# A change to a kernel

A Trainium2 kernel in raw Bass. Each change is traced through the code before it is run; then its result is given, and at the end why.

## The inputs

From the reference program:

~~~python
D_MODEL = 1024
BATCH = 1
SEQ = 1024
DEPTH = 2
CHUNK = 64
N_MIXERS = 3
HEAD_DIM = 64
ROPE_THETA = 10000.0
NORM_EPS = 1e-6
SWA_HEADS = D_MODEL // HEAD_DIM
SWA_KV_HEADS = SWA_HEADS // 8
SWA_GROUP = SWA_HEADS // SWA_KV_HEADS
SWA_WINDOW = 128
SWA_WINDOW_CHUNKS = SWA_WINDOW // CHUNK
SWA_KEYS = SWA_WINDOW_CHUNKS * CHUNK
SWA_Q_WIDTH = SWA_HEADS * HEAD_DIM
SWA_KV_WIDTH = SWA_KV_HEADS * HEAD_DIM
GMLP_BLOCK = 128
GMLP_WIDTH = 2 * D_MODEL
GMLP_GROUPS = 8
GMLP_GROUP_WIDTH = GMLP_WIDTH // GMLP_GROUPS
SB_HEADS = D_MODEL // HEAD_DIM
SB_BLOCK = 128
MLP_HIDDEN = 4 * D_MODEL
N_SWA_LAYERS = (DEPTH + N_MIXERS - 1) // N_MIXERS
N_GMLP_LAYERS = (DEPTH + N_MIXERS - 2) // N_MIXERS
N_SB_LAYERS = (DEPTH + N_MIXERS - 3) // N_MIXERS
MAX_POS_OFFSET = 4096
kernel_name = 'hybrid_chunk_causal_swa_gmlp_stickbreaking_trunk'
~~~

The reference program's inputs, by name, type and shape:

~~~text
x: float32 [1, 1024, 1024]
c: float32 [1, 1024]
positions: int32 [1, 1024]
norm1_gain: float32 [2, 1024]
norm2_gain: float32 [2, 1024]
mod_w: float32 [2, 1024, 6144]
mod_b: float32 [2, 6144]
swa_w_qkv: float32 [1, 1024, 1280]
swa_q_gain: float32 [1, 64]
swa_k_gain: float32 [1, 64]
swa_sinks: float32 [1, 16]
swa_w_o: float32 [1, 1024, 1024]
gmlp_w_uv: float32 [1, 1024, 4096]
gmlp_v_gain: float32 [1, 2048]
gmlp_w_s: float32 [1, 8, 128, 128]
gmlp_s_bias: float32 [1, 8, 128]
gmlp_w_o: float32 [1, 2048, 1024]
sb_w_qkv: float32 [0, 1024, 3072]
sb_w_o: float32 [0, 1024, 1024]
mlp_w1: float32 [2, 1024, 4096]
mlp_w2: float32 [2, 4096, 1024]
~~~

## The kernel

This version passes the check below. Parts that the changes do not touch are left out, as marked.

~~~python
import concourse.bass as bass
from concourse import mybir
from contextlib import ExitStack
D = 1024
S = 1024
P = 128
KC = D // P
HALF = 512
HEADS, KV, HD = 16, 2, 64
GROUP = HEADS // KV
CHUNK = 64
NCH = S // CHUNK
PAD = CHUNK
HIDDEN = 4 * D
MLP_GROUPS = HIDDEN // D
GWIDTH = 2 * D
VCH = GWIDTH // P
EPS = 1e-6
MAGIC = 12582912.0
TWO_PI_1 = 6.28125
TWO_PI_2 = 0.0019350051879882812
TWO_PI_3 = 3.019915981956753e-07
# ... lines 23 to 30 stand in the diff
U_MLP[1] = U_GU + 2 * 2 * KC
UNITS = U_MLP[1] + 2 * KC * MLP_GROUPS
SHIFT1, SCALE1, GATE1, SHIFT2, SCALE2, GATE2 = range(6)
PARTS = 12
def build(nc, x_in, c_in, pos_in, weights, mod_w, cols, mats, ws_in, bias_in, q_dram, v_dram, out):
    f32, f32r, i32 = mybir.dt.float32, mybir.dt.float32r, mybir.dt.int32
    ALU = mybir.AluOpType
    ACT = mybir.ActivationFunctionType
    X = mybir.AxisListType.X
    ctx = ExitStack()
    with ctx:
        def sb(name, shape, dt=f32, where=ctx):
            return where.enter_context(nc.sbuf_tensor(name, shape, dt))
# ... lines 44 to 62 left out
        h_hi = sb("h_hi", [P, KC, S], f32r)
        h_lo = sb("h_lo", [P, KC, S], f32r)
        with ExitStack() as attn:
            kf = sb("kf", [HD, KV, PAD + S], f32, attn)
            vt = sb("vt", [P, PAD + S], f32, attn)
            v_s = sb("v_s", [P, NCH, P], f32, attn)
            with ExitStack() as rope:
                cos = sb("cos", [P, S], f32, rope)
                sin = sb("sin", [P, S], f32, rope)
                qa = sb("qa", [P, 2, S], f32, rope)
                qb = sb("qb", [P, 2, S], f32, rope)
                oa = sb("oa", [P, 2, S], f32, rope)
# ... lines 75 to 92 left out
        mod_acc = sb("mod_acc", [P, S])
        tmp = sb("tmp", [P, 2, S])
        mod_t = sb("mod_t", [P, 2, S])
        sumsq = mod_t[:, 1, :]
        pp = [ctx.enter_context(nc.psum_tensor(f"pp{i}", [P, S], f32)) for i in range(4)]
        ngain = lambda n: colt[:, KC * n:KC * n + KC]
        mod_b = lambda part: colt[:, 4 * KC + KC * part:4 * KC + KC * part + KC]
        o = 4 * KC + PARTS * KC
        qgain_a, qgain_b, kgain = (colt[:, o + i:o + i + 1] for i in range(3))
        inv_freq = colt[:, o + 3:o + 4]
# ... lines 103 to 105 left out
        sel_q = colt[:, sink0 + 8:sink0 + 12]
        sel_k = colt[:, sink0 + 12:sink0 + 14]
        raw_in = [sem("raw_in0"), sem("raw_in1")]
        hi_done, lo_done = sem("hi_done"), sem("lo_done")
        gemm = sem("gemm")
        evac = [sem("evac0"), sem("evac1")]
# ... lines 112 to 114 left out
        pos_s = sem("pos_s")
        dv = sem("dv")
        cexp, angle, trig = sem("cexp"), sem("angle"), sem("trig")
        mt_in = [sem("mt_in0"), sem("mt_in1")]
        mt_used = sem("mt_used")
# ... lines 120 to 125 left out
        q_sq, q_sum, q_ss, q_sd = sem("q_sq"), sem("q_sum"), sem("q_ss"), sem("q_sd")
        q_rc, q_rb, q_bc, q_cs = sem("q_rc"), sem("q_rb"), sem("q_bc"), sem("q_cs")
        k_normed, k_swap, k_roped, kf_in = sem("k_normed"), sem("k_swap"), sem("k_roped"), sem("kf_in")
        q_roped, q_out = sem("q_roped"), sem("q_out")
        pads = sem("pads")
# ... lines 131 to 155 left out
        def _(sp):
            sp.dma_start(cond[:, 0, :], c_in).then_inc(c_ld, 16)
            sp.dma_start(colt[:, :], cols).then_inc(const_in, 16)
            sp.dma_start(ones[:, :], mats[:, 1, :]).then_inc(const_in, 16)
            sp.dma_start(ident[:, :], mats[:, 0, :]).then_inc(const_in, 16)
            sp.dma_start(qa[:, 0, :].bitcast(i32), pos_in).then_inc(pos_s, 16)
            for i in range(4):
                sp.dma_start(x[:, 2 * i:2 * i + 2, :], x_in[:, 2 * i:2 * i + 2, :]).then_inc(x_ld[i], 16)
            for q in range(2 * KC):
                if q == KC:
                    for s in range(2):
                        sp.dma_start(w_raw[:, s, :, :], weights[s]).then_inc(raw_in[s], 16)
                sp.dma_start(mod_first[:, q, :], mod_w[q]).then_inc(mf_in[q], 16)
            def load_block(pair, s):
                sp.wait_ge(lo_done, pair * 2 + (s - 1))
                sp.dma_start(w_raw[:, s, :, :], weights[pair * 2 + s]).then_inc(raw_in[s], 16)
            def save_q(j):
                sp.wait_ge(q_roped, j + 1)
                for i in range(4):
# ... lines 175 to 196 stand in the diff
                for g in range(KV):
                    load_q(n * 2 + g, n, g)
            with sp.Fori(7, UNITS // 2) as pair:
                for s in range(2):
                    load_block(pair, s)
            for n in range(KC):
                sp.wait_ge(evac[n % 2], (UNITS - KC + n) // 2 + 1)
                sp.dma_start(out[n], x[:, n, :]).then_inc(saved, 16)
            sp.wait_ge(saved, 16 * KC)
        @block.gpsimd
        def _(pool):
            def split_lo(pair, s):
                pool.wait_ge(hi_done, pair * 2 + (s + 1))
                nc.gpsimd.tensor_tensor(out=w_lo[:, s, :, :], in0=w_raw[:, s, :, :],
                                        in1=w_hi[:, s, :, :].bitcast(f32), op=ALU.subtract).then_inc(lo_done, 1)
            nc.gpsimd.memset(kf[:, :, 0:PAD], 0.0).then_inc(pads, 1)
            nc.gpsimd.memset(vt[:, 0:PAD], 0.0).then_inc(pads, 1)
            pool.wait_ge(pads, 2)
            with pool.Fori(0, U_WO // 2 + 1) as pair:
                for s in range(2):
                    split_lo(pair, s)
            def normalise(t, g):
                pool.wait_ge(p_sum, t + 1)
                nc.gpsimd.tensor_tensor(out=pr[:, g, :, 0:P], in0=pr[:, g, :, 0:P],
                                        in1=small[:, g, 3, :].unsqueeze(2).to_broadcast([P, 4, P]),
                                        op=ALU.mult).then_inc(p_norm, 1)
            with pool.Fori(0, NCH) as n:
                for g in range(KV):
                    normalise(n * 2 + g, g)
            with pool.Fori(U_WO // 2 + 1, UNITS // 2) as pair:
# ... lines 227 to 229 left out
        def _(act):
            def split_hi(pair, s):
                act.wait_ge(raw_in[s], pair * 16 + 16)
                if not static(pair) or pair:
                    act.wait_ge(gemm, pair * 2 + (s - 1))
                nc.scalar.activation(w_hi[:, s, :, :], w_raw[:, s, :, :], ACT.Copy).then_inc(hi_done, 1)
            def load_mod(q, slot):
                if not static(q) or q >= 2:
                    act.wait_ge(mt_used, q - 1)
                late = 0 if static(q) and q < RING_MLP else 2 * KC
                act.dma_start(mod_t[:, slot, :], mod_w[q + (2 * KC + late)]).then_inc(mt_in[slot], 16)
            def square(k, s):
                nc.scalar.activation(tmp[:, s, :], x[:, bass.ds(k, 1), :].rearrange("p a s -> p (a s)"),
                                     ACT.Square).then_inc(sq_done, 1)
            def norm(n):
# ... lines 245 to 247 left out
                nc.scalar.activation(tmp[:, 1, :].rearrange("p (b m) -> p b m", m=P),
                                     inv[:, 0:KC].unsqueeze(2).to_broadcast([P, KC, P]), ACT.Copy).then_inc(rb_done, 1)
                act.wait_ge(mod_done, 3 * n + 2)
                with act.Fori(0, KC) as k:
                    for half in range(2):
                        cs = slice(HALF * half, HALF * half + HALF)
                        act.wait_ge(t_done, k * 2 + (H_N * n + half + 1))
                        nc.scalar.activation(h_hi[:, bass.ds(k, 1), cs].rearrange("p a s -> p (a s)"), pp[3][:, cs],
                                             ACT.Identity, bias=mod[:, 3 * n, bass.ds(k, 1)]).then_inc(nh_done, 1)
            act.wait_ge(c_ld, 16)
            nc.scalar.activation(cond[:, 1, :], cond[:, 0, :], ACT.Exp, scale=-1.0).then_inc(cexp, 1)
            for k in range(KC):
                if k % 2 == 0:
                    act.wait_ge(x_ld[k // 2], 16)
# ... lines 262 to 279 stand in the diff
                                               inv[:, 0:heads * KC].rearrange("p (b h) -> p b h", h=heads)
                                               .unsqueeze(3).to_broadcast([P, KC, heads, HD // 2]), ACT.Copy)
# ... lines 282 to 338 stand in the diff
                    act.wait_ge(pv_mm, t - 1)
                nc.scalar.activation(pt[:, g, :], pp[1][:, HALF * g:HALF * g + HALF], ACT.Copy).then_inc(p_cp, 1)
            def out_high(t, n, g):
                act.wait_ge(pv_mm, t + 1)
                rows = slice(64 * g, 64 * g + 64)
                nc.scalar.activation(h_hi[rows, :, bass.ds(n * CHUNK, CHUNK)],
                                     pp[2][rows, HALF * g:HALF * g + HALF].rearrange("p (h t) -> p h t", t=CHUNK),
                                     ACT.Copy).then_inc(o_hi, 1)
            def exps(t, g):
                act.wait_ge(p_sub, t + 1)
                nc.scalar.activation(pr[:, g, :, :], pr[:, g, :, :], ACT.Exp, scale=HD ** -0.5).then_inc(p_exp, 1)
            def window(t, n, e):
                if not static(t) or t >= 4:
                    act.wait_ge(pv_mm, t - 2)
                nc.scalar.activation(v_w[:, e, :], v_s[:, bass.ds(n, 1), :].rearrange("p a c -> p (a c)"),
                                     ACT.Copy).then_inc(vw, 1)
# ... lines 355 to 367 left out
            with act.Fori(1, NCH // 2 - 1) as m:
# ... lines 369 to 372 left out
            def residual(pair0, first=0, count=4, split=True):
                with act.Fori(first, first + count) as i:
                    for s in range(2):
                        if split:
                            act.wait_ge(gemm, (i + pair0) * 2 + (s + 1))
                            split_hi(i + (pair0 + 1), s)
                        act.wait_ge(evac[s], i + (pair0 + 1))
                        square(i * 2 + s, s)
            act.wait_ge(o_lo, 2 * NCH)
            for part in range(2):
                act.dma_start(mod_late[:, KC * part:KC * part + KC, :],
                              mod_w[4 * KC + KC * part:4 * KC + KC * part + KC].rearrange("q p s -> p q s")).then_inc(late_in[part], 16)
            residual(U_WO // 2)
            norm(1)
            def mlp(layer):
                pair0 = U_MLP[layer] // 2
                c0 = KC * MLP_GROUPS * layer
                def group(g, last=False):
                    with act.Fori(0, 4) as i:
                        for s in range(2):
                            c = g * KC + i * 2 + s
                            pair = g * 8 + i + pair0
                            if layer == 0:
                                act.wait_ge(ss_done, g * KC + 2 * KC)
                                load_mod(c + RING_MLP, s)
                            act.wait_ge(gemm, pair * 2 + (s + 1))
                            act.wait_ge(hid, c + (HID_MLP[layer] - 1))
                            nc.scalar.activation(tmp[:, s, :], pp[s][:, :], ACT.Relu).then_inc(relu, 1)
                            split_hi(pair + 1, s)
                            act.wait_ge(evac[s], pair + 1)
                            nc.scalar.activation(hid_hi[:, bass.ds(i * 2 + s, 1), :].rearrange("p a s -> p (a s)"),
                                                 tmp[:, s, :], ACT.Copy).then_inc(hd_hi, 1)
# ... lines 405 to 409 left out
                with act.Fori(0, MLP_GROUPS - layer) as g:
# ... lines 411 to 415 left out
            def v_unit(i, s):
                c = i * 2 + s
                load_mod(c + RING_GV, s)
                act.wait_ge(gemm, c + (U_GV + 1))
                split_hi(i + (U_GV // 2 + 1), s)
                if not static(c) or c >= 2:
                    act.wait_ge(vtr_mm, c - 1)
                nc.scalar.activation(tmp[:, s, :], pp[s][:, :], ACT.Gelu).then_inc(evac[s], 1)
            def v_copy(c, s, before):
# ... lines 425 to 427 left out
                nc.scalar.activation(v_out[:, s, :], pp[2][:, :], ACT.Copy).then_inc(v_copied, 1)
# ... lines 429 to 437 left out
            with act.Fori(2, VCH // 2) as i:
# ... lines 439 to 448 left out
            with act.Fori(0, 2) as kb:
# ... lines 450 to 455 left out
                with act.Fori(0, 4) as i:
                    for s in range(2):
# ... lines 458 to 461 left out
                        act.wait_ge(gemm, pair * 2 + (s + 1))
                        split_hi(pair + 1, s)
                        act.wait_ge(hid, c + HID_G)
                        nc.scalar.activation(u_t[:, :], pp[s][:, :], ACT.Gelu).then_inc(evac[s], 1)
                        act.wait_ge(t_mul, c + 1)
                        nc.scalar.activation(hid_hi[:, bass.ds(i * 2 + s, 1), :].rearrange("p a s -> p (a s)"),
                                             pp[2][:, :], ACT.Copy).then_inc(t_hi, 1)
# ... lines 469 to 472 left out
        def _(dve):
            chain = [0]
            def own(ins):
                chain[0] += 1
                ins.then_inc(dv, 1)
                dve.wait_ge(dv, chain[0])
            V = nc.vector
            def add_square(idx, s, first=False):
                dve.wait_ge(sq_done, idx + 1)
                dve.wait_ge(ss_done, idx) if not static(idx) or idx else None
                V.tensor_tensor(out=sumsq, in0=sumsq, in1=tmp[:, s, :], op=ALU.add).then_inc(ss_done, 1)
            def scale_add(tile, k, counter):
                V.scalar_tensor_tensor(out=mod_acc[:, :], in0=tile, scalar=cond[:, 2, bass.ds(k, 1)],
                                       in1=mod_acc[:, :], op0=ALU.mult, op1=ALU.add).then_inc(counter, 1)
            def mod_step(q, k, slot, loads):
                dve.wait_ge(mt_in[slot], loads * 16)
                if not static(q) or q:
                    dve.wait_ge(mt_used, q)
                scale_add(mod_t[:, slot, :], k, mt_used)
            def mod_part(part):
                dve.wait_ge(mod_mm, part + 1)
                V.tensor_tensor(out=mod[:, bass.ds(part, 1), :].rearrange("p a k -> p (a k)"),
                                in0=pp[3][:, HALF:HALF + KC], in1=colt[:, bass.ds(part * KC + 4 * KC, KC)],
                                op=ALU.add).then_inc(mod_done, 1)
                V.memset(mod_acc[:, :], 0.0).then_inc(acc_zero, 1)
                dve.wait_ge(acc_zero, part + 2)
# ... lines 499 to 501 left out
            def norm(n):
                dve.wait_ge(mod_done, 3 * n + 2)
                own(V.scalar_tensor_tensor(out=amp[:, n, :], in0=mod[:, 3 * n + 1, :], scalar=1.0,
                                           in1=colt[:, KC * n:KC * n + KC], op0=ALU.add, op1=ALU.mult))
                dve.wait_ge(bc_done, n + 1)
                def scaled(k, half):
                    cs = slice(HALF * half, HALF * half + HALF)
                    V.scalar_tensor_tensor(out=pp[3][:, cs], in0=x[:, bass.ds(k, 1), cs].rearrange("p a s -> p (a s)"),
                                           scalar=amp[:, n, bass.ds(k, 1)], in1=pp[2][:, cs],
                                           op0=ALU.mult, op1=ALU.mult).then_inc(t_done, 1)
                def low(k, half):
                    cs = slice(HALF * half, HALF * half + HALF)
                    dve.wait_ge(nh_done, k * 2 + (H_N * n + half + 1))
                    V.scalar_tensor_tensor(out=h_lo[:, bass.ds(k, 1), cs].rearrange("p a s -> p (a s)"),
                                           in0=pp[3][:, cs], scalar=mod[:, 3 * n, bass.ds(k, 1)],
                                           in1=h_hi[:, bass.ds(k, 1), cs].rearrange("p a s -> p (a s)").bitcast(f32),
                                           op0=ALU.add, op1=ALU.subtract).then_inc(h_done, 1)
                scaled(0, 0)
                scaled(0, 1)
                with dve.Fori(0, KC - 1) as k:
                    for half in range(2):
                        low(k, half)
                        dve.wait_ge(h_done, k * 2 + (H_N * n + half + 1))
                        scaled(k + 1, half)
                low(KC - 1, 0)
                low(KC - 1, 1)
            V.memset(vscale[:, 0, :], 0.0).then_inc(hid, 1)
            V.memset(vscale[:, 1, :], 0.0).then_inc(hid, 1)
            own(V.memset(sumsq, 0.0))
            V.memset(mod_acc[:, :], 0.0).then_inc(acc_zero, 1)
            dve.wait_ge(cexp, 1)
# ... lines 533 to 552 stand in the diff
            for part in range(2):
                dve.wait_ge(acc_zero, part + 1)
                for k in range(KC):
                    q = part * KC + k
                    dve.wait_ge(mf_in[q], 16)
                    if q:
                        dve.wait_ge(mf_used, q)
# ... lines 560 to 566 stand in the diff
                    q = mod_q[0]
# ... lines 568 to 602 stand in the diff
                                               op0=ALU.mult, op1=ALU.mult))
                turn(oa, qa, qgain_a, 0)
                turn(ob, qb, qgain_b, 1)
                own(V.tensor_tensor(out=oa[:, slot, :], in0=oa[:, slot, :], in1=ob[:, slot, :], op=ALU.subtract))
                turn(qb, qb, qgain_b, 0)
# ... lines 608 to 613 stand in the diff
                if not static(t) or t >= 2:
                    dve.wait_ge(p_norm, t - 1)
                V.tensor_reduce(out=small[:, g, 2, :], in_=pr[:, g, :, :], axis=X, op=ALU.add).then_inc(p_tot, 1)
                dve.wait_ge(p_tot, t + 1)
                V.reciprocal(small[:, g, 3, :], small[:, g, 2, :]).then_inc(p_sum, 1)
            def maxima(t, g):
                lo = PAD if static(t) and t < 2 else 0
                sc = pp[0][:, HALF * g:HALF * g + HALF].rearrange("p (r k) -> p r k", k=P)
                dve.wait_ge(sc_mm, t + 1)
                if not static(t) or t >= 2:
                    dve.wait_ge(p_tr, t - 1)
                V.tensor_reduce(out=small[:, g, 0, :], in_=sc[:, :, lo:], axis=X, op=ALU.max).then_inc(p_max, 1)
                dve.wait_ge(p_max, t * 2 + 1)
# ... lines 627 to 631 left out
                V.tensor_tensor(out=pr[:, g, :, P:P + 1], in0=sink8[:, 4 * g:4 * g + 4].unsqueeze(2),
                                in1=small[:, g, 1, :].unsqueeze(2), op=ALU.subtract)
                V.tensor_tensor(out=pr[:, g, :, lo:P], in0=sc[:, :, lo:],
                                in1=small[:, g, 1, :].unsqueeze(2).to_broadcast([P, 4, P - lo]),
                                op=ALU.subtract).then_inc(p_sub, 1)
            def out_low(t, n, g):
                rows = slice(64 * g, 64 * g + 64)
                cs = bass.ds(n * CHUNK, CHUNK)
                dve.wait_ge(o_hi, t + 1)
                V.tensor_tensor(out=h_lo[rows, :, cs],
                                in0=pp[2][rows, HALF * g:HALF * g + HALF].rearrange("p (h t) -> p h t", t=CHUNK),
                                in1=h_hi[rows, :, cs].bitcast(f32), op=ALU.subtract).then_inc(o_lo, 1)
# ... lines 644 to 654 left out
            with dve.Fori(1, NCH // 2 - 1) as m:
# ... lines 656 to 659 left out
            def residual(pair0, n0, gate, first=0, count=4, late=None, zeroed=None):
                with dve.Fori(first, first + count) as i:
                    for s in range(2):
                        xn = x[:, bass.ds(i * 2 + s, 1), :].rearrange("p a s -> p (a s)")
                        dve.wait_ge(gemm, (i + pair0) * 2 + (s + 1))
                        V.scalar_tensor_tensor(out=xn, in0=pp[s][:, :], scalar=mod[:, gate, bass.ds(i * 2 + s, 1)],
                                               in1=xn, op0=ALU.mult, op1=ALU.add).then_inc(evac[s], 1)
# ... lines 667 to 674 left out
            own(V.memset(sumsq, 0.0))
            for late in range(2):
                dve.wait_ge(late_in[late], 16)
                residual(U_WO // 2, X_WO, GATE1, 2 * late, 2, late)
                mod_part(4 + late)
            deviations(1)
            norm(1)
            def mlp(layer):
                pair0 = U_MLP[layer] // 2
                c0 = KC * MLP_GROUPS * layer
                with dve.Fori(0, MLP_GROUPS) as g:
                    with dve.Fori(0, 4) as i:
                        for s in range(2):
# ... lines 688 to 691 left out
                            V.scalar_tensor_tensor(out=tmp[:, s, :], in0=pp[s][:, :], scalar=0.0, in1=tmp[:, s, :],
                                                   op0=ALU.max, op1=ALU.mult).then_inc(evac[s], 1)
                            dve.wait_ge(hd_hi, c + (c0 + 1))
                            V.tensor_tensor(out=hid_lo[:, bass.ds(i * 2 + s, 1), :].rearrange("p a s -> p (a s)"),
                                            in0=tmp[:, s, :],
                                            in1=hid_hi[:, bass.ds(i * 2 + s, 1), :].rearrange("p a s -> p (a s)").bitcast(f32),
                                            op=ALU.subtract).then_inc(hid, 1)
                    if layer == 0:
                        mod_part(g + 6)
# ... lines 701 to 706 left out
            for half in range(2):
                with dve.Fori(4 * half, 4 * half + 4) as i:
# ... lines 709 to 716 left out
                mod_part(10 + half)
# ... lines 718 to 722 left out
            own(V.reciprocal(vscale[:, 0, :], vscale[:, 0, :]))
            V.scalar_tensor_tensor(out=vscale[:, 1, :], in0=vmean[:, :, 0], scalar=-1.0, in1=vscale[:, 0, :],
                                   op0=ALU.mult, op1=ALU.mult).then_inc(v_sc, 1)
            dve.wait_ge(v_sc, 1)
            V.memset(ws[64:128, :, 0:64], 0.0).then_inc(wsz, 1)
            with dve.Fori(0, 2) as kb:
                with dve.Fori(0, 4) as i:
                    for s in range(2):
# ... lines 731 to 733 left out
                        for b in range(KC):
                            ins = V.tensor_scalar(vf[:, s, b, :], vf[:, s, b, :], vscale[:, 0, b:b + 1],
                                                  vscale[:, 1, b:b + 1], ALU.mult, ALU.add)
# ... lines 737 to 739 left out
                        V.scalar_tensor_tensor(out=mixed, in0=mixed, scalar=colt[:, bass.ds(c + vgain0, 1)],
                                               in1=bias[:, bass.ds(i, 1), :].to_broadcast([P, KC, P]),
                                               op0=ALU.mult, op1=ALU.add).then_inc(s_gain, 1)
                        dve.wait_ge(s_gain, c + 1)
                        dve.wait_ge(evac[s], pair + 1)
                        V.tensor_tensor(out=pp[2][:, :], in0=pp[2][:, :], in1=u_t[:, :], op=ALU.mult).then_inc(t_mul, 1)
                        dve.wait_ge(t_hi, c + 1)
                        V.tensor_tensor(out=hid_lo[:, bass.ds(i * 2 + s, 1), :].rearrange("p a s -> p (a s)"),
                                        in0=pp[2][:, :],
                                        in1=hid_hi[:, bass.ds(i * 2 + s, 1), :].rearrange("p a s -> p (a s)").bitcast(f32),
                                        op=ALU.subtract).then_inc(hid, 1)
# ... lines 751 to 756 left out
        def _(pe):
            T = nc.tensor
            def ready(pair, s):
                pe.wait_ge(lo_done, pair * 2 + (s + 1))
                if not static(pair) or pair:
                    pe.wait_ge(evac[s], pair)
            def products(s, k, hi, lo):
                for w, parts in ((w_hi, (hi, lo)), (w_lo, (hi,))):
                    for r in parts:
                        for half in range(2):
                            cs = slice(HALF * half, HALF * half + HALF)
# ... lines 768 to 771 left out
            def unit(pair, s, hi, lo, chunk_ready=None, hooks=None):
                ready(pair, s)
                for k in range(KC):
                    if chunk_ready:
                        pe.wait_ge(chunk_ready[0], chunk_ready[1] + k)
                    last = products(s, k, hi, lo)
                    if hooks and k in hooks:
                        hooks[k]()
                last.then_inc(gemm, 1)
            def normed_pair(pair, n):
                ready(pair, 0)
                ready(pair, 1)
                for k in range(KC + LAG):
                    if k < KC:
                        pe.wait_ge(h_done, H_N * n + 2 * k + 2)
                        last = products(0, k, h_hi, h_lo)
                        if k == KC - 1:
                            last.then_inc(gemm, 1)
                    if k >= LAG:
                        last = products(1, k - LAG, h_hi, h_lo)
                last.then_inc(gemm, 1)
            def mod_columns(part, counter, count):
# ... lines 794 to 798 left out
            def token_sums(heads, select, counter):
                src = mod_t[:, 1, :] if select is None else tmp[:, 0, :]
                sel = ones[:, 0:1] if select is None else select
                for b in range(KC):
                    last = T.matmul(pp[2][:, heads * b:heads * b + heads], src[:, P * b:P * b + P], sel,
                                    start=True, stop=True)
                last.then_inc(counter, 1)
            def spread(counter):
                for b in range(KC):
                    last = T.matmul(pp[2][:, P * b:P * b + P], tmp[:, 1, P * b:P * b + P], ident[:, :],
                                    start=True, stop=True)
                last.then_inc(counter, 1)
            def sum_squares(n, squares):
                pe.wait_ge(ss_done, squares)
                token_sums(1, None, ss_mm)
                pe.wait_ge(rb_done, n + 1)
                spread(bc_done)
            pe.wait_ge(const_in, 48)
            sum_squares(0, KC)
# ... lines 818 to 851 stand in the diff
                if not static(t) or t >= 2:
                    pe.wait_ge(p_sub, t - 1)
                for r in range(4):
                    last = T.matmul(pp[0][:, HALF * g + P * r:HALF * g + P * r + P], qf[:, g, P * r:P * r + P],
                                    kf[:, g, bass.ds(n * CHUNK, P)], start=True, stop=True)
                last.then_inc(sc_mm, 1)
            def turn(t, g):
                pe.wait_ge(p_norm, t + 1)
                if not static(t) or t >= 2:
                    pe.wait_ge(p_cp, t - 1)
                for r in range(4):
                    last = T.transpose(pp[1][:, HALF * g + P * r:HALF * g + P * r + P], pr[:, g, r, 0:P], ident[:, :])
# ... lines 864 to 879 left out
            pe.wait_ge(kf_in, 16 * 4)
            pe.wait_ge(evac[0], U_WO // 2)
            pe.wait_ge(evac[1], U_WO // 2)
            pe.wait_ge(q_cs, 8)
# ... lines 884 to 886 left out
            with pe.Fori(1, NCH // 2 - 1) as m:
# ... lines 888 to 892 left out
            for late in range(2):
                with pe.Fori(U_WO // 2 + 2 * late, U_WO // 2 + 2 * late + 2) as pair:
                    for s in range(2):
                        unit(pair, s, h_hi, h_lo)
                mod_columns(4 + late, mf_used, 3 * KC + KC * late)
            sum_squares(1, 2 * KC)
            def h_units(pair0, first, count=4):
                with pe.Fori(first, count) as i:
                    for s in range(2):
                        unit(i + pair0, s, h_hi, h_lo)
            def hid_units(pair0, hid0, after=None):
                unit(pair0, 0, hid_hi, hid_lo, (hid, hid0 + 1))
                if after:
                    after()
                unit(pair0, 1, hid_hi, hid_lo)
                with pe.Fori(1, 4) as i:
                    for s in range(2):
                        unit(i + pair0, s, hid_hi, hid_lo)
            def mlp(layer):
# ... lines 912 to 918 left out
                with pe.Fori(1, MLP_GROUPS) as g:
# ... lines 920 to 923 left out
            def v_turn(c, s, pair):
                pe.wait_ge(evac[s], pair + 1)
                if not static(c) or c:
                    pe.wait_ge(v_copied, c)
                for b in range(KC):
                    last = T.transpose(pp[2][:, P * b:P * b + P], tmp[:, s, P * b:P * b + P], ident[:, :])
# ... lines 930 to 933 left out
            with pe.Fori(1, 4) as i:
                unit(i + gv, 0, h_hi, h_lo)
                v_turn(i * 2 - 1, 1, i + (gv - 1))
                unit(i + gv, 1, h_hi, h_lo)
                v_turn(i * 2, 0, i + gv)
            unit(gv + 4, 0, h_hi, h_lo)
            v_turn(7, 1, gv + 3)
            mod_columns(10, mt_used, RING_GV + KC)
            unit(gv + 4, 1, h_hi, h_lo)
            v_turn(8, 0, gv + 4)
            with pe.Fori(5, 8) as i:
                unit(i + gv, 0, h_hi, h_lo)
                v_turn(i * 2 - 1, 1, i + (gv - 1))
                unit(i + gv, 1, h_hi, h_lo)
# ... lines 948 to 958 left out
            with pe.Fori(0, 2) as kb:
                with pe.Fori(0, 4) as i:
                    for s in range(2):
                        unit(kb * KC + i + U_GU // 2, s, h_hi, h_lo)
# ... lines 963 to 966 left out
def kernel(x, c, positions, norm1_gain, norm2_gain, mod_w, mod_b, swa_w_qkv, swa_q_gain, swa_k_gain,
# ... lines 968 to 970 left out
    import concourse.bacc as bacc
    from concourse.bass_utils import run_bass_kernel_spmd
    def blocks(w):
        k, n = w.shape
        return w.reshape(k // D, KC, P, n // P, P).transpose(0, 3, 2, 1, 4)
    def columns(v):
        return v.reshape(-1, P).T
    f = {k: np.asarray(v) for k, v in dict(
        x=x, c=c, positions=positions, n1=norm1_gain, n2=norm2_gain, mw=mod_w, mb=mod_b, qkv=swa_w_qkv, qg=swa_q_gain,
        kg=swa_k_gain, sinks=swa_sinks, wo=swa_w_o, uv=gmlp_w_uv, vg=gmlp_v_gain, ws=gmlp_w_s, sb=gmlp_s_bias,
        go=gmlp_w_o, w1=mlp_w1, w2=mlp_w2).items()}
    wq = f["qkv"][0][:, :HEADS * HD].reshape(D, 4, 4, 2, HD // 2).transpose(0, 1, 3, 2, 4).reshape(D, HEADS * HD)
# ... lines 983 to 989 stand in the diff
            order.extend((up[KC * g:KC * g + KC], down[g]))
    mlp_blocks(0)
    uv, go = blocks(f["uv"][0])[0], blocks(f["go"][0])
    order.append(uv[VCH:])
    for kb in range(2):
        order.extend((uv[KC * kb:KC * kb + KC], go[kb]))
    mlp_blocks(1)
    half = np.concatenate([f["qg"][0][:HD // 2]] * 4), np.concatenate([f["qg"][0][HD // 2:]] * 4)
    kgain = np.concatenate([f["kg"][0][:HD // 2]] * 2 + [f["kg"][0][HD // 2:]] * 2)
    freq = (10000.0 ** (-np.arange(0, HD, 2) / HD)).astype(np.float32)
    sinks = np.repeat(f["sinks"][0].reshape(KV * 4, 2).T, CHUNK, axis=0)
    cols = np.concatenate(
        [columns(g) for g in (f["n1"][0], f["n2"][0], f["n1"][1], f["n2"][1])]
        + [columns(f["mb"].reshape(-1))]
        + [a[:, None] for a in (half[0], half[1], kgain, np.tile(freq, 4), np.full(P, EPS, np.float32))]
        + [columns(f["vg"][0]), sinks, (np.arange(P)[:, None] // 32 == np.arange(4)).astype(np.float32),
           (np.arange(P)[:, None] // 32 % 2 == np.arange(KV)).astype(np.float32)], axis=1)
    mats = np.stack([np.eye(P), np.ones((P, P))], axis=1).astype(np.float32)
    arrays = {
# ... lines 1009 to 1011 left out
        "weights": np.concatenate(order),
# ... lines 1013 to 1021 left out
    q_dram = nc.dram_tensor("q_dram", (NCH, KV, HD, GROUP, CHUNK), mybir.dt.float32, kind="Internal").ap()
# ... lines 1023 to 1027 left out
~~~

## The check

Each version is built for the chip and then run in the instruction-level simulator with its race detector on. The run must end, and the outputs must be finite and agree with the reference within bounds. A version can fail by a data race, a semaphore race, a deadlock, NaN or inf, wrong values, a read of memory that it has not written, or a refusal by the build. The simulator fills memory that was never written with NaN and refuses most reads of bytes that still belong to an earlier tile.

## Change 1, to the kernel above

~~~diff
--- before.py
+++ after.py
@@ -23,8 +23,8 @@
 PI = 3.1415925
 TWO_PI = 6.283185307179586
 LAG = 3
-U_K, U_V, U_Q = 0, 1, 2
-U_WO = U_Q + KC
+U_Q, U_K, U_V = 0, KC, KC + 1
+U_WO = KC + 2
 U_MLP = [U_WO + KC, 0]
 U_GV = U_MLP[0] + 2 * KC * MLP_GROUPS
 U_GU = U_GV + VCH
@@ -175,22 +175,23 @@
                     head = 4 * (j % 2) + i
                     for part, src in ((0, oa), (1, ob)):
                         sp.dma_start(q_dram[:, j // 2, 32 * part:32 * part + 32, head, :].rearrange("n d t -> d n t"),
-                                     src[32 * i:32 * i + 32, (j + 1) % 2, :].rearrange("d (n t) -> d n t", t=CHUNK)).then_inc(q_out, 16)
-            with sp.Fori(1, 4) as pair:
+                                     src[32 * i:32 * i + 32, j % 2, :].rearrange("d (n t) -> d n t", t=CHUNK)).then_inc(q_out, 16)
+            with sp.Fori(1, 3) as pair:
                 for s in range(2):
                     load_block(pair, s)
             for j in range(3):
-                load_block(4 + j, 0)
                 save_q(j)
-                if j < 2:
-                    load_block(4 + j, 1)
+                for s in range(2):
+                    load_block(3 + j, s)
+            load_block(6, 0)
+            save_q(3)
             load_block(6, 1)
-            save_q(3)
             def load_q(t, n, g):
                 if not static(t) or t >= 2:
                     sp.wait_ge(sc_mm, t - 1)
                 sp.dma_start(qf[:, g, :], q_dram[n, g]).then_inc(qf_in[g], 16)
             sp.wait_ge(q_out, 16 * 8 * 4)
+            sp.wait_ge(k_roped, 2)
             for g in range(KV):
                 load_q(g, 0, g)
             with sp.Fori(1, NCH) as n:
@@ -262,18 +263,18 @@
                 if k >= 2:
                     act.wait_ge(ss_done, k - 1)
                 square(k, k % 2)
-            act.wait_ge(angle, 1)
-            nc.scalar.activation(cos[:, :], cos[:, :], ACT.Sin).then_inc(trig, 1)
-            nc.scalar.activation(sin[:, :], sin[:, :], ACT.Sin).then_inc(trig, 1)
             split_hi(0, 0)
             split_hi(0, 1)
             act.wait_ge(const_in, 48)
             norm(0)
+            act.wait_ge(angle, 1)
+            nc.scalar.activation(cos[:, :], cos[:, :], ACT.Sin).then_inc(trig, 1)
+            nc.scalar.activation(sin[:, :], sin[:, :], ACT.Sin).then_inc(trig, 1)
             def head_roots(j, heads):
-                act.wait_ge(q_ss, j + 2)
+                act.wait_ge(q_ss, j + 1)
                 nc.scalar.activation(root[:, 0:heads * KC], pp[2][:, 0:heads * KC], ACT.Sqrt,
                                      bias=eps, scale=1.0 / HD).then_inc(q_sd, 1)
-                act.wait_ge(q_rc, j + 2)
+                act.wait_ge(q_rc, j + 1)
                 spread = tmp[:, 1, :].rearrange("p (b r h d) -> p b r h d", b=KC, h=heads, d=HD // 2)
                 for r in range(4 // heads):
                     ins = nc.scalar.activation(spread[:, :, r, :, :],
@@ -282,57 +283,52 @@
                 ins.then_inc(q_rb, 1)
             load_mod(0, 0)
             load_mod(1, 1)
+            for j in range(4):
+                slot = j % 2
+                act.wait_ge(gemm, 2 * j + 1)
+                split_hi(j + 1, 0)
+                if j >= 2:
+                    act.wait_ge(q_roped, j - 1)
+                nc.scalar.activation(qa[:, slot, :], pp[0][:, :], ACT.Copy).then_inc(evac[0], 1)
+                if j:
+                    load_mod(4 * j, 0)
+                load_mod(4 * j + 2, 0) if j == 0 else load_mod(4 * j + 1, 1)
+                act.wait_ge(gemm, 2 * j + 2)
+                split_hi(j + 1, 1)
+                nc.scalar.activation(qb[:, slot, :], pp[1][:, :], ACT.Copy).then_inc(evac[1], 1)
+                if j:
+                    act.wait_ge(q_roped, j)
+                act.wait_ge(evac[0], j + 1)
+                nc.scalar.activation(tmp[:, 0, :], qa[:, slot, :], ACT.Square).then_inc(q_sq, 1)
+                act.wait_ge(evac[1], j + 1)
+                nc.scalar.activation(tmp[:, 1, :], qb[:, slot, :], ACT.Square).then_inc(q_sq, 1)
+                load_mod(4 * j + 3, 1) if j == 0 else load_mod(4 * j + 2, 0)
+                head_roots(j, 4)
+                if j:
+                    load_mod(4 * j + 3, 1)
             act.wait_ge(gemm, U_K + 1)
-            split_hi(1, 0)
+            act.wait_ge(q_roped, 3)
             nc.scalar.activation(qa[:, 0, :], pp[0][:, :], ACT.Copy).then_inc(evac[0], 1)
-            act.wait_ge(evac[0], 1)
+            act.wait_ge(q_roped, 4)
+            act.wait_ge(evac[0], U_K // 2 + 1)
             nc.scalar.activation(tmp[:, 0, :], qa[:, 0, :], ACT.Square).then_inc(q_sq, 1)
-            act.wait_ge(gemm, U_V + 1)
-            split_hi(1, 1)
-            nc.scalar.activation(vt[:, PAD:], pp[1][:, :], ACT.Copy).then_inc(evac[1], 1)
-            load_mod(2, 0)
-            load_mod(3, 1)
-            head_roots(-1, KV)
+            split_hi(5, 0)
+            head_roots(4, KV)
             act.wait_ge(k_normed, 1)
             act.dma_start(qb[0:64, 0, :], qa[64:128, 0, :]).then_inc(k_swap, 16)
             act.dma_start(qb[64:128, 0, :], qa[0:64, 0, :]).then_inc(k_swap, 16)
-            load_mod(4, 0)
-            load_mod(5, 1)
+            act.wait_ge(gemm, U_V + 1)
+            nc.scalar.activation(vt[:, PAD:], pp[1][:, :], ACT.Copy).then_inc(evac[1], 1)
+            split_hi(5, 1)
+            act.wait_ge(k_roped, 2)
+            for g in range(KV):
+                for part in range(2):
+                    act.dma_start(kf[32 * part:32 * part + 32, g, PAD:],
+                                  oa[64 * part + 32 * g:64 * part + 32 * g + 32, 0, :]).then_inc(kf_in, 16)
             for j in range(4):
-                pair = U_Q // 2 + j
-                slot = (j + 1) % 2
-                act.wait_ge(gemm, 2 * pair + 1)
-                split_hi(pair + 1, 0)
-                if j == 1:
-                    act.wait_ge(k_roped, 2)
-                elif j:
-                    act.wait_ge(q_roped, j - 1)
-                nc.scalar.activation(qa[:, slot, :], pp[0][:, :], ACT.Copy).then_inc(evac[0], 1)
-                if j:
-                    load_mod(5 + 3 * j, (5 + 3 * j) % 2)
-                if 6 + 3 * j < 2 * KC:
-                    load_mod(6 + 3 * j, j % 2)
-                if j == 0:
-                    act.wait_ge(k_roped, 2)
-                    for g in range(KV):
-                        for part in range(2):
-                            act.dma_start(kf[32 * part:32 * part + 32, g, PAD:],
-                                          oa[64 * part + 32 * g:64 * part + 32 * g + 32, 0, :]).then_inc(kf_in, 16)
-                act.wait_ge(gemm, 2 * pair + 2)
-                split_hi(pair + 1, 1)
-                nc.scalar.activation(qb[:, slot, :], pp[1][:, :], ACT.Copy).then_inc(evac[1], 1)
-                if j:
-                    act.wait_ge(q_roped, j)
-                act.wait_ge(evac[0], 2 + j)
-                nc.scalar.activation(tmp[:, 0, :], qa[:, slot, :], ACT.Square).then_inc(q_sq, 1)
-                act.wait_ge(evac[1], 2 + j)
-                nc.scalar.activation(tmp[:, 1, :], qb[:, slot, :], ACT.Square).then_inc(q_sq, 1)
-                if 7 + 3 * j < 2 * KC:
-                    load_mod(7 + 3 * j, (7 + 3 * j) % 2)
                 act.wait_ge(v_tr, j + 1)
                 nc.scalar.activation(v_s[:, 4 * j:4 * j + 4, :],
                                      pp[3][:, 0:HALF].rearrange("p (n c) -> p n c", n=4), ACT.Copy).then_inc(v_cp, 1)
-                head_roots(j, 4)
             def probs_copy(t, g):
                 act.wait_ge(p_tr, t + 1)
                 if not static(t) or t >= 2:
@@ -533,20 +529,8 @@
             own(V.tensor_scalar(cond[:, 1, :], cond[:, 1, :], 1.0, None, ALU.add))
             own(V.reciprocal(cond[:, 1, :], cond[:, 1, :]))
             own(V.tensor_tensor(out=cond[:, 2, :], in0=cond[:, 0, :], in1=cond[:, 1, :], op=ALU.mult))
-            dve.wait_ge(pos_s, 16)
             dve.wait_ge(const_in, 48)
             V.tensor_scalar(sink8[:, :], colt[:, sink0:sink0 + 2 * 4], 8.0, None, ALU.mult).then_inc(sink8_done, 1)
-            own(V.tensor_copy(cos[:, :], qa[:, 0, :].bitcast(i32)))
-            own(V.tensor_scalar(sin[:, :], cos[:, :], inv_freq, None, ALU.mult))
-            own(V.tensor_scalar(cos[:, :], sin[:, :], 1.0 / TWO_PI, MAGIC, ALU.mult, ALU.add))
-            own(V.tensor_scalar(cos[:, :], cos[:, :], MAGIC, None, ALU.subtract))
-            for part in (TWO_PI_1, TWO_PI_2, TWO_PI_3):
-                own(V.scalar_tensor_tensor(out=sin[:, :], in0=cos[:, :], scalar=-part, in1=sin[:, :],
-                                           op0=ALU.mult, op1=ALU.add))
-            own(V.tensor_scalar(sin[:, :], sin[:, :], -PI, PI, ALU.max, ALU.min))
-            own(V.scalar_tensor_tensor(out=cos[:, :], in0=sin[:, :], scalar=-1.0, in1=sin[:, :],
-                                       op0=ALU.mult, op1=ALU.max))
-            V.tensor_scalar(cos[:, :], cos[:, :], -1.0, PI / 2, ALU.mult, ALU.add).then_inc(angle, 1)
             for k in range(KC):
                 add_square(k, k % 2)
             deviations(0)
@@ -560,7 +544,18 @@
                     scale_add(mod_first[:, q, :], k, mf_used)
                 mod_part(part)
             norm(0)
-            dve.wait_ge(trig, 2)
+            dve.wait_ge(pos_s, 16)
+            own(V.tensor_copy(cos[:, :], qa[:, 0, :].bitcast(i32)))
+            own(V.tensor_scalar(sin[:, :], cos[:, :], inv_freq, None, ALU.mult))
+            own(V.tensor_scalar(cos[:, :], sin[:, :], 1.0 / TWO_PI, MAGIC, ALU.mult, ALU.add))
+            own(V.tensor_scalar(cos[:, :], cos[:, :], MAGIC, None, ALU.subtract))
+            for part in (TWO_PI_1, TWO_PI_2, TWO_PI_3):
+                own(V.scalar_tensor_tensor(out=sin[:, :], in0=cos[:, :], scalar=-part, in1=sin[:, :],
+                                           op0=ALU.mult, op1=ALU.add))
+            own(V.tensor_scalar(sin[:, :], sin[:, :], -PI, PI, ALU.max, ALU.min))
+            own(V.scalar_tensor_tensor(out=cos[:, :], in0=sin[:, :], scalar=-1.0, in1=sin[:, :],
+                                       op0=ALU.mult, op1=ALU.max))
+            V.tensor_scalar(cos[:, :], cos[:, :], -1.0, PI / 2, ALU.mult, ALU.add).then_inc(angle, 1)
             mod_q = [0]
             def mods(count):
                 for _ in range(count):
@@ -568,35 +563,24 @@
                     mod_step(q, q % KC, q % 2, q // 2 + 1)
                     mod_q[0] += 1
             def head_reciprocals(j, heads):
-                dve.wait_ge(q_sd, j + 2)
+                dve.wait_ge(q_sd, j + 1)
                 V.reciprocal(inv[:, 0:heads * KC], root[:, 0:heads * KC]).then_inc(q_rc, 1)
-                dve.wait_ge(q_bc, j + 2)
-            mods(2)
-            head_reciprocals(-1, KV)
-            V.scalar_tensor_tensor(out=qa[:, 0, :], in0=qa[:, 0, :], scalar=kgain, in1=pp[2][:, :],
-                                   op0=ALU.mult, op1=ALU.mult).then_inc(k_normed, 1)
-            mods(2)
-            dve.wait_ge(k_normed, 1)
-            own(V.tensor_tensor(out=tmp[:, 0, :], in0=qa[:, 0, :], in1=cos[:, :], op=ALU.mult))
-            dve.wait_ge(k_swap, 32)
-            own(V.tensor_tensor(out=tmp[:, 1, :], in0=qb[:, 0, :], in1=sin[:, :], op=ALU.mult))
-            for r, op in ((slice(0, 64), ALU.subtract), (slice(64, 128), ALU.add)):
-                V.tensor_tensor(out=oa[r, 0, :], in0=tmp[r, 0, :], in1=tmp[r, 1, :], op=op).then_inc(k_roped, 1)
+                dve.wait_ge(q_bc, j + 1)
             for j in range(4):
-                slot = (j + 1) % 2
-                mods(1)
-                dve.wait_ge(q_sq, 1 + 2 * (j + 1))
+                slot = j % 2
+                if j == 2:
+                    mod_part(2)
+                mods(2)
+                dve.wait_ge(q_sq, 2 * (j + 1))
                 V.tensor_tensor(out=tmp[:, 0, :], in0=tmp[:, 0, :], in1=tmp[:, 1, :], op=ALU.add).then_inc(q_sum, 1)
-                if j == 1:
-                    mod_part(2)
                 mods(1)
                 head_reciprocals(j, 4)
+                if j == 0:
+                    dve.wait_ge(trig, 2)
                 V.tensor_tensor(out=tmp[:, 0, :], in0=cos[:, :], in1=pp[2][:, :], op=ALU.mult).then_inc(q_cs, 1)
                 V.tensor_tensor(out=tmp[:, 1, :], in0=sin[:, :], in1=pp[2][:, :], op=ALU.mult).then_inc(q_cs, 1)
                 dve.wait_ge(q_cs, 2 * j + 2)
-                if j == 1:
-                    dve.wait_ge(kf_in, 16 * 4)
-                elif j:
+                if j >= 2:
                     dve.wait_ge(q_out, 16 * 8 * (j - 1))
                 def turn(dst, src, gain, by):
                     own(V.scalar_tensor_tensor(out=dst[:, slot, :], in0=src[:, slot, :], scalar=gain, in1=tmp[:, by, :],
@@ -608,6 +592,16 @@
                 turn(qa, qa, qgain_a, 1)
                 V.tensor_tensor(out=ob[:, slot, :], in0=qb[:, slot, :], in1=qa[:, slot, :], op=ALU.add).then_inc(q_roped, 1)
                 mods(1)
+            head_reciprocals(4, KV)
+            V.scalar_tensor_tensor(out=qa[:, 0, :], in0=qa[:, 0, :], scalar=kgain, in1=pp[2][:, :],
+                                   op0=ALU.mult, op1=ALU.mult).then_inc(k_normed, 1)
+            dve.wait_ge(k_normed, 1)
+            own(V.tensor_tensor(out=tmp[:, 0, :], in0=qa[:, 0, :], in1=cos[:, :], op=ALU.mult))
+            dve.wait_ge(q_out, 16 * 8 * 3)
+            dve.wait_ge(k_swap, 32)
+            own(V.tensor_tensor(out=tmp[:, 1, :], in0=qb[:, 0, :], in1=sin[:, :], op=ALU.mult))
+            for r, op in ((slice(0, 64), ALU.subtract), (slice(64, 128), ALU.add)):
+                V.tensor_tensor(out=oa[r, 0, :], in0=tmp[r, 0, :], in1=tmp[r, 1, :], op=op).then_inc(k_roped, 1)
             mod_part(3)
             def sums(t, g):
                 dve.wait_ge(p_exp, t + 1)
@@ -818,34 +812,33 @@
             for part in range(2):
                 mod_columns(part, mf_used, KC * part + KC)
             def head_squares(j):
-                if j < 0:
-                    pe.wait_ge(q_sq, 1)
+                if j == 4:
+                    pe.wait_ge(q_sq, 9)
                 else:
                     pe.wait_ge(q_sum, j + 1)
-                    if j:
-                        pe.wait_ge(q_cs, 2 * j)
-                    else:
-                        pe.wait_ge(k_normed, 1)
-                token_sums(*((KV, sel_k) if j < 0 else (4, sel_q)), q_ss)
+                if j:
+                    pe.wait_ge(q_cs, 2 * j)
+                token_sums(*((KV, sel_k) if j == 4 else (4, sel_q)), q_ss)
             def head_spread(j):
-                pe.wait_ge(q_rb, j + 2)
+                pe.wait_ge(q_rb, j + 1)
                 spread(q_bc)
             normed_pair(0, 0)
-            for j in range(4):
-                unit(1 + j, 0, h_hi, h_lo, hooks={3: lambda: head_squares(j - 1), 6: lambda: head_spread(j - 1)})
+            for j in range(3):
+                unit(1 + j, 0, h_hi, h_lo, hooks={3: lambda: head_squares(j), 6: lambda: head_spread(j)})
                 unit(1 + j, 1, h_hi, h_lo)
                 if j == 1:
                     mod_columns(2, mt_used, KC)
-                pe.wait_ge(evac[1], 1)
-                pe.wait_ge(pads, 2)
+            unit(4, 0, h_hi, h_lo, hooks={3: lambda: head_squares(3), 6: lambda: head_spread(3)})
+            unit(4, 1, h_hi, h_lo, hooks={4: lambda: head_squares(4), 7: lambda: head_spread(4)})
+            pe.wait_ge(evac[1], U_V // 2 + 1)
+            pe.wait_ge(pads, 2)
+            for j in range(4):
                 if j:
                     pe.wait_ge(v_cp, j)
                 for r in range(4):
                     n = 4 * j + r
                     last = T.transpose(pp[3][:, P * r:P * r + P], vt[:, CHUNK * n:CHUNK * n + P], ident[:, :])
                 last.then_inc(v_tr, 1)
-            head_squares(3)
-            head_spread(3)
             mod_columns(3, mt_used, 2 * KC)
             def scores(t, n, g):
                 pe.wait_ge(qf_in[g], n * 16 + 16)
@@ -983,7 +976,7 @@
     wk = f["qkv"][0][:, HEADS * HD:HEADS * HD + P].reshape(D, KV, 2, HD // 2).transpose(0, 2, 1, 3).reshape(D, P)
     wv = f["qkv"][0][:, HEADS * HD + P:]
     wo = f["wo"][0].reshape(KV, GROUP, HD, D).transpose(1, 0, 2, 3).reshape(D, D)
-    order = [blocks(wk)[0], blocks(wv)[0], blocks(wq)[0], blocks(wo)[0]]
+    order = [blocks(wq)[0], blocks(wk)[0], blocks(wv)[0], blocks(wo)[0]]
     def mlp_blocks(layer):
         up, down = blocks(f["w1"][layer])[0], blocks(f["w2"][layer])
         for g in range(MLP_GROUPS):
~~~

### Trace

1. Hunks in order.
   - Constants: U_Q=0, U_K=8, U_V=9, U_WO=10. The K and V units move from pair 0 to pair 4.
   - `sp`: `oa`/`ob` slot becomes `j % 2`; static loads are pairs 3 to 6 between saves; `k_roped` is awaited before `load_q`.
   - `act`: the Sin calls follow `norm(0)`; thresholds are `j + 1`; the Q loop comes first, then K, V, the `kf` DMAs and the `v_s` copies.
   - `dve`: the angle block follows `norm(0)`; `mods` are regrouped 2/1/1; K rope follows the Q loop.
   - `pe`: head hooks shift by one unit; the K head runs inside unit(4,1); transposes follow it.
   - Host: `order` is q, k, v, o.

2. Do the counts downstream hold? The old U_WO was 2+8=10 and the new one is 8+2=10, so U_MLP, U_GV and U_GU keep their values. Evacuations are four Q plus one K on evac[0], and four Q plus one V on evac[1], 5 each. PE waits for `U_WO // 2` = 5. `order` matches units 0-7 Q, 8 K, 9 V.

3. Weight ring. `split_hi(j+1,0)` waits gemm >= 2j+1, the unit that last read slot 0. `load_block(pair,s)` waits lo_done 2*pair+s-1. On SP, pairs 1 and 2 come from the Fori, pair 3 after save_q(0), 4 after save_q(1), 5 after save_q(2), (6,0), save_q(3), (6,1), then the Fori from 7. Each block is loaded once, as are splits 0 to 5 before `residual`, whose first split is pair 6.

4. Can SP starve PE? save_q(0) needs q_roped 1, which needs head_spread(0) in unit(1,0); pair 1 is already queued. save_q(1) needs unit(2,0), pair 2 queued. save_q(2) needs unit(3,0), and pair 3 is loaded after save_q(0). load_block(6,0) waits lo_done 11, thus `split_hi(5,0)`, which needs raw_in[0] 96 (loaded before), gemm 9 and q_roped 4. Q_roped 4 needs q_out 256 only, so save_q(3) standing behind this load is not required. load_block(6,1) needs split_hi(5,1), hence gemm 10 and, ahead of it on act, k_normed 1, hence head_spread(4): q_rb 5, q_rc 5, q_ss 5 and q_sq 9. All come from act, dve and PE without a further SP act. No cycle appears.

5. First trip j=0. PE normed_pair gives gemm 1 and 2. Act copies pp[0] to qa[:,0]. Are the positions there still needed? DVE converts them in the block ending with `.then_inc(angle, 1)`, and act waits angle before Sin, earlier than this copy. Squares give q_sq 2, DVE adds (q_sum 1), PE hook 3 gives q_ss 1, Sqrt gives q_sd 1, reciprocal q_rc 1, spread copy q_rb 1, PE q_bc 1. DVE waits trig 2 before reading cos. `sin`'s last DVE write was waited by `own` before angle.

6. Middle trip j=2. Act waits q_roped 1 before overwriting qa[:,0] and qb[:,0], then q_roped 2 before tmp. DVE waits q_out 128 before oa[:,0]. PE head_squares(2) waits q_cs 4, so pp[2]'s readers are done. Last trip j=3: q_roped 2, q_out 256, q_cs 6, slot 1; consistent with saves reading `j % 2`.

7. Modulation stream. Load order in act is 0,1 | 2,3 | 4,5,6,7 | 8..11 | 12..15, slot q%2 throughout. load_mod(3) waits mt_used 2 (mods(2) gives it before q_sq); load_mod(5) waits 4, from the closing mods(1) of j=0; load_mod(7) waits 6, supplied by mods(2) of j=1. For j=2, DVE's mod_part(2) needs PE's columns after unit(2,1), which wait mt_used 8, reached at the end of j=1. Act's load_mod(8) and (9) wait 7 and 8, already reached. The memset of mod_acc is waited by acc_zero 4 before q=8. The final total is 16, matching mod_columns(3).

8. K head. Act waits q_roped 3 before qa[:,0] (j=2's slot) and 4 before tmp. Q_sq becomes 9; head_squares(4) waits q_sq 9 and q_cs 8. Hook 7 runs after the last product and before `last.then_inc(gemm, 1)`; `last` is unit's own local, still the product's matmul, so gemm 10 marks the product. The hook's transfers use pp[2], while the product uses pp[1]. `k_swap` writes qb[:,0] after k_normed, beyond q_roped 3. The tmp writes of K rope follow q_bc 5, past both PE reads.

9. Does pp[2] get overwritten by PV while K's normalisation reads it? q_cs 8 no longer covers that read. PE's `pe.wait_ge(kf_in, 16 * 4)` follows k_roped, which follows k_normed, so it is covered.

10. K rope writes oa[:,0], read by save_q(2). `dve.wait_ge(q_out, 16 * 8 * 3)` asks for 384, yet save_q(3) may be in flight on the same counter. By the Trainium skill's page on DMA, two in-flight DMAs sharing one semaphore can fill each other's count. The unchanged waits at j=2 (128, with save_q(1) possibly issued) and j=3 (256, with save_q(2) possibly issued) have precisely this form on the same SP queue, and that version is stated to pass the check. This keeps a residual risk, not a new class of fault.

11. Reuse of the rope space. `qf`, `pr`, `pt` and `v_w` have their allocation in lines left out. SP now waits q_out 512 and k_roped 2; the latter follows the last reads of cos, sin, qa and qb, k_swap included. The one read outstanding is the kf DMA from oa[:,0]. Were qf laid over oa, load_q would race it. The attention buffers' visible shapes come to about 4+4+4+1 KiB, less than the 16 KiB of cos, sin and qa that stand ahead of oa. The lines placing them are left out, so this closes only as likely. Act's own v_w writes come after k_roped 2, and pr and pt writes come after sc_mm, hence after kf_in.

12. V. vt is written after gemm 10; PE waits evac[1] 5 and pads 2, then transposes into pp[3]'s first bank, alternating with v_cp. Prior readers of pp[3] ended at h_done, awaited in normed_pair. mod_columns(3) uses the second bank after mod_part(2)'s read, which preceded mt_used 16. Act reaches the v_tr waits once k_roped arrives; that needs q_out 384 and k_swap, none depending on v_cp. DVE's mod_part(3) comes after k_roped, so no cycle there.

13. Weighing. No certain fault was met. The riskiest new access is DVE's write of oa[:,0] against save_q(2), closed by the q_out 384 wait in the form the check already accepts; second is qf over released space, held by `sp.wait_ge(k_roped, 2)`. A data race is the likeliest alternative. The forecast is a pass.

Verdict before the run: it passes the check (chance of passing: 82 in 100).

### Result

The version passed the check.

## Why change 1 passed

A near version failed with a data race:

~~~text
RaceCondition: Single-core race (core 0)
READ(mod_acc) without proper synchronization with prior op WRITE(mod_acc) which is DVE instruction #109, but this READ is only synchronized with DVE instructions through #108.
[cut]
~~~

From that version to this one:

~~~diff
--- before.py
+++ after.py
@@ -192,4 +192,5 @@
                 sp.dma_start(qf[:, g, :], q_dram[n, g]).then_inc(qf_in[g], 16)
             sp.wait_ge(q_out, 16 * 8 * 4)
+            sp.wait_ge(k_roped, 2)
             for g in range(KV):
                 load_q(g, 0, g)
@@ -568,9 +569,9 @@
             for j in range(4):
                 slot = j % 2
+                if j == 2:
+                    mod_part(2)
                 mods(2)
                 dve.wait_ge(q_sq, 2 * (j + 1))
                 V.tensor_tensor(out=tmp[:, 0, :], in0=tmp[:, 0, :], in1=tmp[:, 1, :], op=ALU.add).then_inc(q_sum, 1)
-                if j == 2:
-                    mod_part(2)
                 mods(1)
                 head_reciprocals(j, 4)
~~~

The easiest place to break is `mod_acc`, where DVE builds one modulation part at a time and PE reads it in `mod_columns(2, mt_used, KC)`. A part has KC = 8 steps. The trip j=0 runs `mods(2)`, `mods(1)`, `mods(1)`, which is q=0 to 3, and j=1 runs q=4 to 7. Part 2 is therefore complete when j=2 begins. There `mod_part(2)` stands before `mods(2)`. It waits `mod_mm` 3, takes the result, zeroes `mod_acc`, and waits `acc_zero` 4 before q=8 adds anything.

In the near version `mods(2)` came first, so q=8 and q=9 could write `mod_acc` after waiting only for their tile and for `mt_used`. PE's read was asked to wait for `mt_used` 8, which q=7 supplies. The message fits: the read is synchronized through DVE #108 while #109 also writes. Likely #108 is q=7 and #109 is q=8. The values would also mix two parts when the write comes first.

The rule comes from the code and the message: a counter that reaches 8 orders the reader after step 7, and nothing in it holds back step 8. The kernel before the change kept this too: its eighth step was the first `mods(1)` of j=1, and `mod_part(2)` followed before the next `mods(1)`.

The trace in hindsight. The forecast was right. Step 7 decided it: it counted eight steps before j=2 and closed q=8 with "acc_zero 4". One phrase there is false: load_mod(8) and (9) "wait 7 and 8, already reached". The count 7 is reached, through q_rc 2, but act has then waited only for q_roped 1, and the eighth step follows q_roped 2. The wait for 8 can block; it ends because tile 7 was already issued. Step 11 guessed at the placing of buffers in left-out lines; the pass shows no race seen there. Step 10's doubt about the shared q_out count is settled for the simulator only.

To carry over. When accumulation steps are regrouped over loop trips, recount which step completes each part, and check that the part's read-out and clearing come before the next part's first step. A counter wait in the reader does not hold back the writer's next step.
